# A change to a kernel

A Trainium2 kernel in raw Bass. Each change is traced through the code before it is run; then its result is given, and at the end why.

## The inputs

From the reference program:

~~~python
D_MODEL = 1024
BATCH = 1
SEQ = 256
DEPTH = 4
DEC_BATCH = 8
DEC_SEQ = 1
PAST_LEN = 256
PAGE_SIZE = 128
N_MIXERS = 3
N_RET_LAYERS = (DEPTH + 2) // 3
N_POOL_LAYERS = (DEPTH + 1) // 3
N_ATT_LAYERS = DEPTH // 3
RET_HEADS = 4
RET_DK = D_MODEL // RET_HEADS
RET_DV = 2 * D_MODEL // RET_HEADS
RET_CHUNK = 128
RET_IN = 2 * RET_HEADS * RET_DK + 2 * RET_HEADS * RET_DV
POOL_WINDOWS = (2, 4, 8, 16)
POOL_GROUPS = len(POOL_WINDOWS)
POOL_GW = D_MODEL // POOL_GROUPS
POOL_PREV = max(POOL_WINDOWS) - 1
ATT_GROUPS = ((128, 1), (512, 4), (2048, 16))
ATT_HEADS = 16
ATT_DH = D_MODEL // ATT_HEADS
ATT_IN = len(ATT_GROUPS) * 3 * ATT_HEADS * ATT_DH
FFN_HIDDEN = ((8 * D_MODEL + 3 * 256 - 1) // (3 * 256)) * 256
NORM_EPS = 1e-6
GN_EPS = 1e-5
NEG_INF = -1e30
kernel_name = 'hybrid_retention_pool_dilated_decoder_step'
_drawn_inputs = setup_inputs
def setup_inputs(seed: int = 0) -> dict:
    key = jax.random.key(seed)
    ks = jax.random.split(key, 16)
    d = D_MODEL
    def nrm(k, shape, scale=1.0):
        return jax.random.normal(k, shape, jnp.float32) * scale
    wb = [min(w, PAST_LEN) for (w, _) in ATT_GROUPS]
    return {
        'x_prompt': nrm(ks[0], (BATCH, SEQ, d)),
        'x_sample': nrm(ks[1], (DEC_BATCH, DEC_SEQ, d)),
        'state_ret': nrm(ks[2], (N_RET_LAYERS, DEC_BATCH, RET_HEADS, RET_DK, RET_DV)),
        'state_pool': nrm(ks[3], (N_POOL_LAYERS, DEC_BATCH, POOL_PREV, d)),
        'cache_kv_g0': nrm(ks[4], (N_ATT_LAYERS, DEC_BATCH, wb[0], 2, ATT_HEADS, ATT_DH)),
        'cache_kv_g1': nrm(ks[5], (N_ATT_LAYERS, DEC_BATCH, wb[1], 2, ATT_HEADS, ATT_DH)),
        'cache_kv_g2': nrm(ks[6], (N_ATT_LAYERS, DEC_BATCH, wb[2], 2, ATT_HEADS, ATT_DH)),
        'norm_gains': 1.0 + nrm(ks[7], (DEPTH, 4, d), 0.05),
        'w_in_ret': nrm(ks[8], (N_RET_LAYERS, d, RET_IN), d ** -0.5),
        'w_out_ret': nrm(ks[9], (N_RET_LAYERS, RET_HEADS * RET_DV, d), (RET_HEADS * RET_DV) ** -0.5),
        'w_grp_pool': nrm(ks[10], (N_POOL_LAYERS, POOL_GROUPS, POOL_GW, POOL_GW), POOL_GW ** -0.5),
        'scale_pool': 1.0 + nrm(ks[11], (N_POOL_LAYERS, d), 0.1),
        'w_in_attn': nrm(ks[12], (N_ATT_LAYERS, d, ATT_IN), d ** -0.5),
        'w_out_attn': nrm(ks[13], (N_ATT_LAYERS, d, d), d ** -0.5),
        'w_ffn_in': nrm(ks[14], (DEPTH, d, 2 * FFN_HIDDEN), d ** -0.5),
        'w_ffn_out': nrm(ks[15], (DEPTH, FFN_HIDDEN, d), FFN_HIDDEN ** -0.5),
    }
def setup_inputs(seed=0):
    import zlib
    import numpy as np
    out = dict(_drawn_inputs(seed))
    spreads = {}
    factors = {}
    for name, (base, spread) in spreads.items():
        noise = np.random.default_rng([zlib.crc32(name.encode()), seed]).standard_normal(out[name].shape)
        drawn = base * np.exp(spread * noise) if base else spread * noise
        out[name] = __import__('jax').numpy.asarray(drawn.astype(out[name].dtype))
    for name, factor in factors.items():
        out[name] = (out[name] * factor).astype(out[name].dtype)
    return out
~~~

## The kernel

This version passes the check below. Parts that the changes do not touch are left out, as marked.

~~~python
from contextlib import ExitStack
import numpy as np
import concourse.bass as bass
from concourse import mybir
F32 = mybir.dt.float32
F32R = mybir.dt.float32r
ALU = mybir.AluOpType
ACT = mybir.ActivationFunctionType
AX = mybir.AxisListType
P = 128
D = 1024
SEQ = 256
DECB = 8
T = SEQ + DECB
KD = D // P
DEPTH = 4
FFN = 2816
KF = FFN // P
RH, RDK, RDV = 4, 256, 512
AH, ADH = 16, 64
GROUPS = ((128, 1), (512, 4), (2048, 16))
WINDOWS = (2, 4, 8, 16)
PREV = 15
EPS_RMS, EPS_GN = 1e-6, 1e-5
GAMMA = [1.0 - 2.0 ** (-5 - h) for h in range(RH)]
UC = 256
UMAX = 8 * UC
RAW = 3
SPL = 3
ST = 5
FO_K = ((0, 6), (6, 11), (11, 17), (17, 22))
N_SUB = 2 * DEPTH
def slopes():
    n = len(GROUPS) * AH
    return (2.0 ** (-8.0 * np.arange(1, n + 1) / n)).reshape(len(GROUPS), AH)
# ... lines 36 to 56 left out
    at = 0
# ... lines 58 to 78 left out
RET_TAB = 2 * RH * P + RH + DECB
NEW_ROW = (96, 112, 80)
ATT_TAB = 3 * P + 6 * P + 2 * AH + 8 * DECB
def trunk(nc, io):
# ... lines 83 to 86 left out
    def rows(w):
        return w.rearrange("(k p) n -> p k n", p=P)
    units = []
    where = {}
    for sub in range(N_SUB):
# ... lines 92 to 116 left out
            wi, wo = rows(w_in_attn[0]), rows(w_out_attn[0])
            for quad in range(4):
                for g in range(3):
                    for kind in range(3):
                        c = (g * 3 + kind) * D + quad * UC
                        units.append(wi[:, :, c:c + UC])
            where[sub, "out"] = len(units)
            for p in range(4):
                units.append(wo[:, :, p * UC:(p + 1) * UC])
    NU = len(units)
    size = [int(np.prod(u.shape[1:])) for u in units]
    on_pool = []
    for sub in range(N_SUB):
        end = where[sub + 1, "in"] if sub + 1 < N_SUB else NU
        whole = sub % 2 == 0 and sub // 2 % 3 == 0
        after = sub % 2 == 1 and sub // 2 % 3 == 0
        pooled, next_pooled = sub == 2, sub == 3
        on_pool += [n == 0 if next_pooled and n < 2 else sub > 0 and u % 2 == 1 if n < 2 and not after else
                    u % 2 == 1 or ((whole or pooled) and n >= 2) or (after and n < 2)
                    for n, u in enumerate(range(where[sub, "in"], end))]
    lo_count = [sum(on_pool[v] == on_pool[u] for v in range(u + 1)) for u in range(NU)]
    pair_at = {}
    npair = 0
    for sub in range(N_SUB):
        pair_at[sub, "in"] = npair
        if sub % 2:
            npair += KF
        elif sub // 2 % 3 == 0:
            npair += 24
        elif sub // 2 % 3 == 2:
            npair += 36
        pair_at[sub, "out"] = npair
        npair += 4
    ret_subs = [s for s in range(0, N_SUB, 2) if s // 2 % 3 == 0]
    POOL_SUB, ATT_SUB = 2, 4
    def out_end(sub):
        return where[sub + 1, "in"] if sub + 1 < N_SUB else NU
    def x_at(sub, k):
        return 5 * (sub - 1) + (1, 2, 3, 3, 4, 4, 5, 5)[k]
    def gn_cols(h, late=False):
        if h < RH - 1:
            return slice(0, T)
        return slice(SEQ, T) if late else slice(0, SEQ)
    def gbase(sub):
        return KD * sub
    def sums_at(sub):
        return sub + 1 - (1 if sub > POOL_SUB else 0)
    ctx = ExitStack()
    with ctx:
        def sb(name, shape, dt=F32, stack=ctx):
            return stack.enter_context(nc.sbuf_tensor(name, shape, dt))
        def sem(name):
            return ctx.enter_context(nc.semaphore(name))
        acc = ctx.enter_context(nc.psum_tensor("acc", [P, 4, 512], F32))
        mix = ctx.enter_context(nc.psum_tensor("mix", [P, 4, 512], F32))
# ... lines 172 to 244 left out
        DT = tret[:, 0:RH * P].rearrange("p (h n) -> p h n", h=RH)
        XI = tret[:, RH * P:2 * RH * P].rearrange("p (h n) -> p h n", h=RH)
# ... lines 247 to 254 left out
        dP, dst = sq[0:32, 6, 0:UC], sq[0:32, 7, 2 * P:2 * P + 4]
# ... lines 256 to 260 left out
        TB = (tatt[:, 0:3 * P], tatt[:, 3 * P:9 * P])
        def round_at(n):
            m = n - 8
            return 8 * (m // 9) + m % 9 if 0 <= m < 36 and m % 9 < 8 else None
        def out_k_at(n):
            return {38: 0, 39: 1, 40: 2, 41: 3, 43: 4, 44: 5}.get(n)
        def scores_in(i):
            late = (pair_at[ATT_SUB, "out"] + 1) % 2
            wide_bank = mix[:, 2:4, :] if i <= 24 else acc[:, 2 * late:2 * late + 2, :]
            return wide_bank.rearrange("p b n -> p (b n)")
# ... lines 271 to 273 left out
        hi_split, lo_by_dve, lo_by_pool = sem("hi_split"), sem("lo_by_dve"), sem("lo_by_pool")
# ... lines 275 to 298 left out
            sem("gn_sum"), sem("gn_mu"), sem("gn_cent"), sem("gn_sq"), sem("gn_var"),
            sem("gn_std"), sem("gn_out"))
        ro_hi_ready, ro_lo_ready = sem("ro_hi_ready"), sem("ro_lo_ready")
        tab_pool, prev_in, pool_stored = sem("tab_pool"), sem("prev_in"), sem("pool_stored")
        prev_turned, prev_summed, prev_hi_ready, prev_lo_ready, pad_zeroed = (
            sem("prev_turned"), sem("prev_summed"), sem("prev_hi_ready"), sem("prev_lo_ready"), sem("pad_zeroed"))
        pooled, tail_ready, tail_turned, pout_ready = (
            sem("pooled"), sem("tail_ready"), sem("tail_turned"), sem("pout_ready"))
        tab_att, cache_zeroed, kc_in, vc_in = sem("tab_att"), sem("cache_zeroed"), sem("kc_in"), sem("vc_in")
        row_turned, row_evac, kv_stored = sem("row_turned"), sem("row_evac"), sem("kv_stored")
        new_k_in, new_v_in = sem("new_k_in"), sem("new_v_in")
        row_stored = [sem(f"row_stored{i}") for i in range(2)]
        srow_stored = [sem(f"srow_stored{i}") for i in range(2)]
        sc_done, sc_biased, max_ready, p_exp, rl_ready, p_ready = (
            sem("sc_done"), sem("sc_biased"), sem("max_ready"), sem("p_exp"), sem("rl_ready"), sem("p_ready"))
        pt_done, pt_ready, pv_done, pv_read = sem("pt_done"), sem("pt_ready"), sem("pv_done"), sem("pv_read")
        qr_turned, qs_hi, qs_ready, qsel_ready = sem("qr_turned"), sem("qs_hi"), sem("qs_ready"), sem("qsel_ready")
        q_staged = sem("q_staged")
        qb_done, qb_read, ds_ready, ds_turned, dmax_ready, dp_exp, dp_ready, dpt_done, dpt_ready, dpv_done, \
            dpv_read = (sem("qb_done"), sem("qb_read"), sem("ds_ready"), sem("ds_turned"), sem("dmax_ready"),
                        sem("dp_exp"), sem("dp_ready"), sem("dpt_done"), sem("dpt_ready"), sem("dpv_done"),
                        sem("dpv_read"))
        fin_turned, fin_by_act, fin_by_dve, stored = (
            sem("fin_turned"), sem("fin_by_act"), sem("fin_by_dve"), sem("stored"))
        block = ctx.enter_context(nc.Block())
        @block.sync
        def _(sp):
            def cache_part(quad, kv):
                buf, landed = ((kc, kc_in), (vc, vc_in))[kv]
                cols = slice(quad * UC, (quad + 1) * UC)
                v0 = cache0[0].rearrange("b w t h e -> w b t (h e)")[:, :, kv, cols]
                sp.dma_start(buf[:, :, 0, :], v0).then_inc(landed, 16)
                v1 = cache1[0].rearrange("b (w s) t h e -> w b s t (h e)", s=4)[:, :, 0, kv, cols]
                sp.dma_start(buf[0:64, :, 1, :], v1).then_inc(landed, 16)
                v2 = cache2[0].rearrange("b (w s) t h e -> w b s t (h e)", s=16)[:, :, 0, kv, cols]
                sp.dma_start(buf[64:80, :, 1, :], v2).then_inc(landed, 16)
            sp.dma_start(x_rows[:, :, 0:D // 2], x_half[:, :, 0:D // 2]).then_inc(in_x, 16)
            for u in range(NU):
                n = u - where[ATT_SUB, "in"]
                if n in (18, 27, 36):
                    sp.wait_ge(qb_read, 8 * (n // 9 - 1))
                    cache_part(n // 9 - 1, 0)
                if n in (22, 31, 40):
# ... lines 342 to 358 left out
        def _(act):
            A = nc.scalar.activation
            def hi(u):
                if u >= NU:
                    return
                act.wait_ge(raw_landed[u % RAW], 16 * (u // RAW + 1))
                if u >= SPL:
                    act.wait_ge(unit_done, u - SPL + 1)
                A(w_hi[:, u % SPL, 0:size[u]], raw[:, u % RAW, 0:size[u]], ACT.Copy).then_inc(hi_split, 1)
            def pre_norm(sub):
                kind = 0 if sub % 2 == 0 else 2
# ... lines 370 to 381 left out
                act.wait_ge(stat, 2 * sub + 1)
                A(std[:], mix[:, 0, 0:T], ACT.Sqrt, bias=eps_rms, scale=1.0 / D).then_inc(std_ready, 1)
            def post_gain(sub, p):
                kind = 1 if sub % 2 == 0 else 3
                for k in (2 * p, 2 * p + 1):
                    column = 17 if sub == POOL_SUB else 4 * (sub // 2) + kind
                    ins = A(y[:, k, :], y[:, k, :], ACT.Copy, scale=gains[:, k, column:column + 1])
                ins.then_inc(y_gained, 1)
# ... lines 390 to 404 left out
            def post_std(sub):
                act.wait_ge(stat, 2 * sub + 2)
                A(std[:], mix[:, 0, 0:T], ACT.Sqrt, bias=eps_rms, scale=1.0 / D).then_inc(std_ready, 1)
                act.wait_ge(acc_read, pair_at[sub, "out"] + 4)
                post_gain(sub, 3)
# ... lines 410 to 414 left out
            def first_norm():
                for k in range(KD):
                    act.wait_ge(init_read, k + 1)
                    A(g_hi[:, k, :], xT[:, k, :], ACT.Copy, scale=gains[:, k, 0:1]).then_inc(g_hi_ready, 1)
                    if k == 1:
                        hi(0)
                hi(1)
                for j in range(4):
                    A(sq[:, 2 * j:2 * j + 2, :], xT[:, 2 * j:2 * j + 2, :], ACT.Square).then_inc(x_squared, 1)
                hi(2)
                act.wait_ge(stat, 1)
                A(std[:], mix[:, 0, 0:T], ACT.Sqrt, bias=eps_rms, scale=1.0 / D).then_inc(std_ready, 1)
            def ret_mixer(sub):
                r = ret_subs.index(sub)
# ... lines 429 to 432 left out
                def st_view(t, n):
                    return t[r, n % 8, n // 8].rearrange("(k p) v -> p k v", p=P)
                loaded, grown = [0], [0]
                def load_to(end):
                    for n in range(loaded[0], min(end, 32)):
                        g = 32 * r + n
                        if g >= ST:
                            act.wait_ge(st_stored[g % ST], 16 * (g // ST))
                            act.wait_ge(qs_done, g - ST + 1)
                        act.dma_start(st[:, g % ST], st_view(state_ret, n)).then_inc(st_landed[g % ST], 16)
                        loaded[0] = n + 1
                def scale_to(end):
                    for n in range(grown[0], min(end, 32)):
                        g = 32 * r + n
                        act.wait_ge(st_landed[g % ST], 16 * (g // ST + 1))
                        A(st[:, g % ST], st[:, g % ST], ACT.Copy, scale=GAMMA[n // 8]).then_inc(st_scaled, 1)
                        grown[0] = n + 1
                def store(n):
                    g = 32 * r + n
                    act.wait_ge(st_updated, g + 1)
                    act.dma_start(st_view(ret_s, n), st[:, g % ST]).then_inc(st_stored[g % ST], 16)
                load_to(ST)
                def sample_rows(gh):
                    act.wait_ge(qs_done, 8 * (gh + 1))
                    A(o_rows[:], mix[:, 0, 0:P], ACT.Copy, scale=1.0 / 16).then_inc(o_rows_ready, 1)
                def sample_out(gh, par):
                    act.wait_ge(os_turned, gh + 1)
                    A(oT[:, par, :, SEQ:T], mix[:, 0, P:2 * P].rearrange("p (v r) -> p v r", v=4)[:, :, 0:DECB],
                      ACT.Copy).then_inc(os_ready, 1)
                def gn_square(h, late=False):
                    cols = gn_cols(h, late)
                    act.wait_ge(gn_cent, 5 * r + h + late + 1)
                    A(gsq[:, :, cols], oT[:, h % 2, :, cols], ACT.Square).then_inc(gn_sq, 1)
                def gn_sqrt(h, late=False):
                    cols = gn_cols(h, late)
                    act.wait_ge(gn_var, 5 * r + h + late + 1)
                    A(gstd[:, cols], mix[:, h // 3, cols], ACT.Sqrt, bias=eps_gn, scale=1.0 / RDV)\
                        .then_inc(gn_std, 1)
                def ro_split(h, late=False):
                    cols = gn_cols(h, late)
                    act.wait_ge(gn_out, 5 * r + h + late + 1)
                    A(ro_hi[:, 4 * h:4 * h + 4, cols], oT[:, h % 2, :, cols], ACT.Copy).then_inc(ro_hi_ready, 1)
                def gate_out(pb, s, par):
                    act.wait_ge(acc_read, pb + s + 1)
                    g2 = gT[:, par, 2 * (s - 4):2 * (s - 4) + 2, :]
                    A(g2, g2, ACT.Silu).then_inc(g_silu, 1)
# ... lines 479 to 575 left out
            def ffn(sub):
# ... lines 577 to 579 left out
                for j in range(KF // 2):
# ... lines 581 to 606 left out
                    act.wait_ge(hid_ready, n + 1)
                    A(h_hi[:, 2 * j:2 * j + 2, :], hid[:, j % 2], ACT.Copy).then_inc(h_hi_ready, 1)
                for p in range(4):
                    for j in range(4):
# ... lines 611 to 615 left out
            def pool_mixer(sub):
                for g in range(4):
                    act.wait_ge(pooled, g + 1)
                    for k in (2 * g, 2 * g + 1):
                        ins = A(sq[:, k, :], y[:, k, :], ACT.Square, scale=gains[:, k, 16:17])
# ... lines 621 to 628 left out
            def att_mixer(sub):
                u0, p0, uo = where[sub, "in"], pair_at[sub, "in"], where[sub, "out"]
                act.wait_ge(cache_zeroed, 2)
                act.dma_start(tatt[:], t_att).then_inc(tab_att, 16)
                def cache_part(quad, kv):
                    buf, landed = ((kc, kc_in), (vc, vc_in))[kv]
                    cols = slice(quad * UC, (quad + 1) * UC)
                    v0 = cache0[0].rearrange("b w t h e -> w b t (h e)")[:, :, kv, cols]
                    act.dma_start(buf[:, :, 0, :], v0).then_inc(landed, 16)
                    v1 = cache1[0].rearrange("b (w s) t h e -> w b s t (h e)", s=4)[:, :, 0, kv, cols]
                    act.dma_start(buf[0:64, :, 1, :], v1).then_inc(landed, 16)
                    v2 = cache2[0].rearrange("b (w s) t h e -> w b s t (h e)", s=16)[:, :, 0, kv, cols]
                    act.dma_start(buf[64:80, :, 1, :], v2).then_inc(landed, 16)
# ... lines 642 to 644 left out
                def row_out(n):
# ... lines 646 to 657 left out
                    A(dst, mix[:, 2, :].rearrange("p (c k) -> p c k", c=2), ACT.Copy)
                    A(srow[:, g, kv, :], mix[0:DECB, 3, 0:UC], ACT.Copy).then_inc(row_evac, 1)
                    act.wait_ge(row_evac, n + 1)
                    cols = slice(quad * UC, (quad + 1) * UC)
# ... lines 662 to 671 left out
                def exps(i):
                    n = 3 * P * (i % 2 + 1)
                    act.wait_ge(max_ready, i + 1)
                    A(sc[i % 2][:, 0:n], sc[i % 2][:, 0:n], ACT.Exp, bias=nmax[:, i % 2:i % 2 + 1],
                      accum_out=lsum[:, i % 2:i % 2 + 1]).then_inc(p_exp, 1)
                def scaled(i):
                    n = 3 * P * (i % 2 + 1)
                    act.wait_ge(rl_ready, i + 1)
                    A(sc[i % 2][:, 0:n], sc[i % 2][:, 0:n], ACT.Copy, scale=rl[:, i % 2:i % 2 + 1])\
                        .then_inc(p_ready, 1)
                def turned_out(i):
                    n = 3 * P * (i % 2 + 1)
                    act.wait_ge(pt_done, i + 1)
                    A(pT[:, 0:n], mix[:, 0:2, :].rearrange("p b n -> p (b n)")[:, 0:n], ACT.Copy)\
                        .then_inc(pt_ready, 1)
                def decode(quad, s):
                    if s == 0:
                        act.wait_ge(qr_turned, quad + 1)
                        A(qs[0:3 * DECB, :], mix[0:3 * DECB, 2, 0:UC], ACT.Copy).then_inc(qs_hi, 1)
                    if s <= 3:
                        act.wait_ge(tab_att, 16)
                        if quad or s:
                            act.wait_ge(qb_done, 8 * quad + 2 * s)
                        at = 9 * P + 2 * AH + 16 * s
                        A(qsel[:].rearrange("p b (j r) -> p (b j) r", j=8),
                          tatt[:, at:at + 16].unsqueeze(2).broadcast_to([P, 16, 16]), ACT.Copy).then_inc(qsel_ready, 1)
                    if s == 5:
                        act.wait_ge(dmax_ready, quad + 1)
                        A(dP, mix[0:32, 2, 0:2 * P], ACT.Exp, bias=dst[:, 0:1], accum_out=dst[:, 1:2])\
                            .then_inc(dp_exp, 1)
                def new_rows(quad, kv):
                    act.wait_ge(row_evac, 6 * quad + 5 + kv)
                    if quad:
                        if kv:
                            act.wait_ge(dpv_read, 2 * quad)
                        else:
                            act.wait_ge(qb_read, 8 * quad)
                    for g in range(3):
                        act.dma_start((kc, vc)[kv][NEW_ROW[g]:NEW_ROW[g] + 1, :, 1, :], srow[:, g, kv, :])\
                            .then_inc((new_k_in, new_v_in)[kv], 16)
                def ao_hi(k):
                    A(g_hi[:, k, :], y[:, k, :], ACT.Copy).then_inc(ao_hi_ready, 1)
                for n in range(36):
                    quad, s = n // 9, n % 9
                    if n:
                        hi(u0 + n + 2)
                    if quad:
                        decode(quad - 1, s)
                    if round_at(n - 1) is not None:
                        scaled(round_at(n - 1))
                    if n and (n - 1) % 3:
                        row_out(2 * ((n - 1) // 3) + (n - 1) % 3 - 1)
                    if s == 8:
                        new_rows(quad, 0)
                    if quad and s == 0:
                        new_rows(quad - 1, 1)
                    if round_at(n - 1) is not None:
                        turned_out(round_at(n - 1))
                    if round_at(n) is not None:
                        exps(round_at(n))
                scaled(24)
                row_out(23)
                for n in range(36, 45):
                    if round_at(n) is not None:
                        exps(round_at(n))
                    decode(3, n - 36)
                    if n == 36:
                        new_rows(3, 1)
                        act.wait_ge(unit_done, u0 + 36)
                        act.wait_ge(pv_read, 24)
                        act.wait_ge(dpv_read, 6)
                    if round_at(n) is not None:
                        scaled(round_at(n))
                    if 36 <= n < 42:
                        ao_hi(n - 36)
                    if round_at(n - 1) is not None:
                        turned_out(round_at(n - 1))
                    if n == 43:
                        hi(uo + 2)
                act.wait_ge(kv_stored, 16 * 12)
                act.wait_ge(pv_read, 32)
                act.wait_ge(dpv_read, 8)
                for k in (6, 7):
                    ao_hi(k)
                for p in range(4):
                    if p:
                        hi(uo + p + 2)
                    post_square(sub, p)
                for par in range(2):
                    act.wait_ge(row_stored[par], 16 * 6)
# ... lines 762 to 776 left out
            for half in range(2):
                cols = slice(512 * half, 512 * half + 512)
                act.wait_ge(fin_turned, 3 * half + 1)
                A(rows_out[:, 0, cols], mix[:, half, :], ACT.Copy).then_inc(fin_by_act, 1)
                act.wait_ge(fin_turned, 3 * half + 3)
                A(srows_out[:, cols], acc[0:DECB, half, :], ACT.Copy).then_inc(fin_by_act, 1)
        @block.vector
        def _(dve):
            TT, TS, STT = nc.vector.tensor_tensor, nc.vector.tensor_scalar, nc.vector.scalar_tensor_tensor
            steps = [0]
            def mark(ins):
                steps[0] += 1
                ins.then_inc(dve_step, 1)
                return steps[0]
            def link(ins):
                dve.wait_ge(dve_step, mark(ins))
            def wide(ap, n):
                return ap.unsqueeze(1).broadcast_to([ap.shape[0], n, ap.shape[-1]])
            def lo(u):
                if u >= NU or on_pool[u]:
                    return
                dve.wait_ge(hi_split, u + 1)
                TT(w_lo[:, u % SPL, 0:size[u]], raw[:, u % RAW, 0:size[u]],
                   w_hi[:, u % SPL, 0:size[u]].bitcast(F32), ALU.subtract).then_inc(lo_by_dve, 1)
            def pair_bank(pair):
                return acc[:, 2 * (pair % 2):2 * (pair % 2) + 2, 0:T]
            def g_rest(sub, k):
                if sub == N_SUB:
                    return
                kind = 0 if sub % 2 == 0 else 2
                dve.wait_ge(g_hi_ready, gbase(sub) + k + 1)
                STT(g_lo[:, k, :], xT[:, k, :],
                    gains[:, k, 4 * (sub // 2) + kind:4 * (sub // 2) + kind + 1],
                    g_hi[:, k, :].bitcast(F32), ALU.mult, ALU.subtract).then_inc(g_lo_ready, 1)
            def pre_sum(sub):
                if sub == POOL_SUB:
                    return
                dve.wait_ge(x_squared, 4 * sub + 2)
                link(TT(sq[:, 0:2, :], sq[:, 0:2, :], sq[:, 2:4, :], ALU.add))
            def pre_rest(sub):
                if sub != POOL_SUB:
                    dve.wait_ge(x_squared, 4 * sub + 3)
                    TT(sq[:, 0:2, :], sq[:, 0:2, :], sq[:, 4:6, :], ALU.add).then_inc(pre_summed, 1)
                if sub == 0:
                    lo(1)
                lo(where[sub, "in"] + 2)
                dve.wait_ge(std_ready, 2 * sub + 1)
                link(nc.vector.reciprocal(rstd_pre[:], std[:]))
            def post_evac(sub, p, u):
# ... lines 826 to 836 left out
                else:
                    src = mix[:, 2:4, 0:T] if p == 2 and sub in ret_subs else pair_bank(pair)
                    nc.vector.tensor_copy(y[:, 2 * p:2 * p + 2, :], src).then_inc(acc_read, 1)
                if p == 2:
                    dve.wait_ge(y_squared, 5 * sub + 2)
# ... lines 842 to 847 left out
                def scaled(a, b):
                    dve.wait_ge(y_gained, 4 * sub + a // 2 + 1)
                    done[a] = mark(TT(y[:, a:b, :], y[:, a:b, :], wide(rstd_post[:], b - a), ALU.mult))
                def added(a, b):
                    dve.wait_ge(dve_step, done[a])
                    TT(xT[:, a:b, :], xT[:, a:b, :], y[:, a:b, :], ALU.add).then_inc(x_new, 1)
# ... lines 854 to 874 left out
            for k in range(KD):
                dve.wait_ge(init_turned, k + 1)
                nc.vector.tensor_copy(gains[:, k, 0:17], mix[:, k % 4, T:T + 17])
                nc.vector.tensor_copy(xT[:, k, :], mix[:, k % 4, 0:T]).then_inc(init_read, 1)
                if k in (3, 4):
                    dve.wait_ge(init_read, k - 2)
# ... lines 881 to 890 left out
                def update(n):
                    g, b = 32 * r + n, n % 8
                    dve.wait_ge(vb_done, g + 1)
                    dve.wait_ge(st_scaled, g + 1)
                    for kt in range(2):
                        ins = STT(st[:, g % ST, kt, :], mix[:, 2, :], k_s[:, n // 8 % 2, kt, b:b + 1],
                                  st[:, g % ST, kt, :], ALU.mult, ALU.add)
                    ins.then_inc(st_updated, 1)
                def gn_first(h):
                    o, cols = oT[:, h % 2], gn_cols(h)
                    dve.wait_ge(o_ready, 2 * (RH * r + h) + 2)
                    if h < 3:
                        dve.wait_ge(os_ready, RH * r + h + 1)
                    TT(gsq[:, 0:2, cols], o[:, 0:2, cols], o[:, 2:4, cols], ALU.add).then_inc(gn_sum, 1)
                def gn_center(h, late=False):
                    cols = gn_cols(h, late)
                    o = oT[:, h % 2, :, cols]
                    dve.wait_ge(gn_mu, 5 * r + h + late + 1)
                    STT(o, wide(mix[:, h // 3, cols], 4), -1.0 / RDV, o, ALU.mult, ALU.add).then_inc(gn_cent, 1)
                def gn_inverse(h, late=False):
                    cols = gn_cols(h, late)
                    dve.wait_ge(gn_std, 5 * r + h + late + 1)
                    link(nc.vector.reciprocal(grstd[:, cols], gstd[:, cols]))
                def gn_last(h, late=False):
                    cols = gn_cols(h, late)
                    o = oT[:, h % 2, :, cols]
                    link(TT(o, o, wide(grstd[:, cols], 4), ALU.mult))
                    dve.wait_ge(g_silu, 2 * (RH * r + h) + 2)
                    TT(o, o, gT[:, h % 2, :, cols], ALU.mult).then_inc(gn_out, 1)
# ... lines 920 to 922 left out
                    def evac(s):
                        dst = (rq[:, par], rk[:], rv[:, 0], rv[:, 1], gT[:, par, 0:2, :], gT[:, par, 2:4, :])[s]
                        dve.wait_ge(unit_done, ub + s + 1)
                        TT(dst, pair_bank(pb + s), wide(rstd_pre[:], 2), ALU.mult).then_inc(acc_read, 1)
# ... lines 927 to 976 left out
            def prev_part(sub):
                lay = (sub + 1) // 2
                TT(gains[:, :, 17], gains[:, :, 16], gains[:, :, 4 * lay + 1], ALU.mult)
                dve.wait_ge(prev_turned, 1)
                for g, w in enumerate(WINDOWS):
                    back = mix[:, 1 + g // 2, (g % 2) * 240:(g % 2) * 240 + 240]\
                        .rearrange("p (k b s) -> p k b s", k=2, b=DECB)
                    ins = nc.vector.tensor_reduce(prev_sum[:, 2 * g:2 * g + 2, :], back[:, :, :, PREV + 1 - w:PREV],
                                                  AX.X, ALU.add)
                ins.then_inc(prev_summed, 1)
            def prev_rest():
                dve.wait_ge(prev_hi_ready, 1)
                for g, w in enumerate(WINDOWS):
                    ins = STT(prev_lo[:, 2 * g:2 * g + 2, :], prev_sum[:, 2 * g:2 * g + 2, :], 1.0 / w,
                              prev_hi[:, 2 * g:2 * g + 2, :].bitcast(F32), ALU.mult, ALU.subtract)
                ins.then_inc(prev_lo_ready, 1)
            def ffn(sub):
                lay = sub // 2
                u0, uo, p0 = where[sub, "in"], where[sub, "out"], pair_at[sub, "in"]
                for j in range(KF // 2):
# ... lines 997 to 1003 left out
                    dve.wait_ge(unit_done, u0 + 2 * j + 1)
                    TT(gate[:, j % 2], pair_bank(p0 + 2 * j), wide(rstd_pre[:], 2), ALU.mult).then_inc(acc_read, 1)
                    lo(u0 + 2 * j + 3)
                    dve.wait_ge(unit_done, u0 + 2 * j + 2)
                    if n:
                        dve.wait_ge(hid_ready, n)
                    TT(up[:], pair_bank(p0 + 2 * j + 1), wide(rstd_pre[:], 2), ALU.mult).then_inc(acc_read, 1)
                    dve.wait_ge(acc_read, p0 + 2 * j + 2)
                    dve.wait_ge(silu_done, n + 1)
                    if n >= 2:
                        dve.wait_ge(h_lo_ready, n - 1)
                    TT(hid[:, j % 2], up[:], silu_gate[:, j % 2], ALU.mult).then_inc(hid_ready, 1)
                for p in range(4):
                    for j in range(4):
                        lo(uo + 4 * p + j + 2)
                    post_evac(sub, p, uo + 4 * p + 3)
            def pool_mixer(sub):
                u0, p0 = where[sub, "in"], pair_at[sub, "out"]
                def evac(g):
                    w = WINDOWS[g]
                    banks = acc[:, 2 * ((p0 + g) % 2):2 * ((p0 + g) % 2) + 2, :]
                    dve.wait_ge(unit_done, u0 + g + 1)
                    if g >= 2:
                        dve.wait_ge(pooled, g - 1)
                        dve.wait_ge(acc_read, p0 + g - 1)
                    link(TT(pad[:, g % 2, :, 16:], banks[:, :, 0:T], wide(rstd_pre[:], 2), ALU.mult))
                    STT(y[:, 2 * g:2 * g + 2, SEQ:T], pad[:, g % 2, :, 16 + SEQ:], 1.0 / w - 1.0,
                        banks[:, :, T:T + DECB], ALU.mult, ALU.add).then_inc(acc_read, 1)
                def window(g):
                    w = WINDOWS[g]
                    src = pad[:, g % 2]
                    if g:
                        dve.wait_ge(pooled, g)
                    for level in range(g + 1):
                        sh, dst = 2 ** level, lev[:, level % 2]
                        link(TT(dst[:, :, 16:], src[:, :, 16:16 + SEQ], src[:, :, 16 - sh:16 + SEQ - sh], ALU.add))
                        src = dst
                    link(TT(src[:, :, 16:32], src[:, :, 16:32], wide(tpool[:, g, :], 2), ALU.mult))
                    STT(y[:, 2 * g:2 * g + 2, 0:SEQ], src[:, :, 16:], 1.0 / w, pad[:, g % 2, :, 16:16 + SEQ],
                        ALU.mult, ALU.subtract).then_inc(pooled, 1)
                dve.wait_ge(pad_zeroed, 1)
                dve.wait_ge(tab_pool, 16)
# ... lines 1046 to 1054 left out
                TT(tail[:], tail[:], gains[:, :, 4 * (sub // 2):4 * (sub // 2) + 1]
                   .broadcast_to([P, KD, PREV + DECB]), ALU.mult).then_inc(tail_ready, 1)
                for j in (3, 4, 5):
                    lo(u0 + j)
            def att_mixer(sub):
                u0, p0, uo = where[sub, "in"], pair_at[sub, "in"], where[sub, "out"]
                s_first = slopes()[0]
                def pv_evac(i):
                    quad, hh, c = i // 8, i % 8 // 2, i % 2
                    a = 64 * (hh % 2)
                    dve.wait_ge(pv_done, i + 1)
                    nc.vector.tensor_copy(y[a:a + 64, 2 * quad + hh // 2, c * P:(c + 1) * P],
                                          mix[a:a + 64, 1, 2 * P:3 * P]).then_inc(pv_read, 1)
                def biased(i):
                    quad, hh, c = i // 8, i % 8 // 2, i % 2
                    n = 3 * P * (c + 1)
                    if i == 0:
                        dve.wait_ge(tab_att, 16)
                    dve.wait_ge(sc_done, i + 1)
                    STT(sc[i % 2][:, 0:n], TB[c], -float(s_first[4 * quad + hh]), scores_in(i)[:, 0:n],
                        ALU.mult, ALU.add).then_inc(sc_biased, 1)
                    dve.wait_ge(sc_biased, i + 1)
                    nc.vector.tensor_reduce(nmax[:, i % 2:i % 2 + 1], sc[i % 2][:, 0:n], AX.X, ALU.max,
                                            negate=True).then_inc(max_ready, 1)
                def inverse(i):
                    dve.wait_ge(p_exp, i + 1)
                    nc.vector.reciprocal(rl[:, i % 2:i % 2 + 1], lsum[:, i % 2:i % 2 + 1]).then_inc(rl_ready, 1)
                def decode(q, s, parts=(0, 1)):
                    if s == 0 and 0 in parts:
# ... lines 1084 to 1089 left out
                    if 1 <= s <= 4:
                        for b in [2 * s - 2 + part for part in parts]:
                            dve.wait_ge(qb_done, 8 * q + b + 1)
                            TT(dprod, kc[:, b], mix[:, 2 + b % 2, :].rearrange("p (x n) -> p x n", x=2), ALU.mult)\
                                .then_inc(qb_read, 1)
                            dve.wait_ge(qb_read, 8 * q + b + 1)
                            link(nc.vector.tensor_reduce(dS[:, :, b, :],
                                                         dprod.rearrange("p x (h e) -> p x h e", h=4),
                                                         AX.X, ALU.add))
                    if s == 4 and 1 in parts:
                        TT(dS, dS, dbias[:, :, 4 * q:4 * q + 4].unsqueeze(2).broadcast_to([P, 2, DECB, 4]),
                           ALU.add).then_inc(ds_ready, 1)
                    if s == 5 and 0 in parts:
                        dve.wait_ge(ds_turned, q + 1)
                        nc.vector.tensor_reduce(dst[:, 0:1], mix[0:32, 2, 0:2 * P], AX.X, ALU.max, negate=True)\
                            .then_inc(dmax_ready, 1)
                    if s == 6 and 0 in parts:
                        dve.wait_ge(vc_in, 16 * 3 * (q + 1))
                        dve.wait_ge(new_v_in, 16 * 3 * (q + 1))
                        dve.wait_ge(dpt_done, q + 1)
                        nc.vector.tensor_copy(sq[:, 7, 64:128], mix[:, 3, 2 * P:2 * P + 64])\
                            .then_inc(dpt_ready, 1)
                def decode_end(q, s):
                    if s == 5:
                        dve.wait_ge(dp_exp, q + 1)
                        link(nc.vector.reciprocal(dst[:, 2:3], dst[:, 1:2]))
                        TS(dP, dP, dst[:, 2:3], None, ALU.mult).then_inc(dp_ready, 1)
                    if s == 7:
                        dve.wait_ge(dpv_done, 2 * q + 1)
                        nc.vector.tensor_copy(dprod, mix[:, 2, :].rearrange("p (x n) -> p x n", x=2))\
                            .then_inc(dpv_read, 1)
                    if s == 8:
                        dve.wait_ge(dpv_done, 2 * q + 2)
                        for half in range(2):
                            a = 64 * half
                            src = mix[a:a + 64, 3, :].rearrange("p (g t j r) -> p g t j r", g=2, t=2, j=4)
                            for t in range(2):
                                ins = nc.vector.tensor_copy(
                                    y[a:a + 64, 2 * q + t, SEQ:T].rearrange("p (g j) -> p g j", g=2),
                                    src[:, :, t, :, 2 * t + half])
                        ins.then_inc(dpv_read, 1)
                def ao_lo(k):
                    dve.wait_ge(ao_hi_ready, k + 1)
                    TT(g_lo[:, k, :], y[:, k, :], g_hi[:, k, :].bitcast(F32), ALU.subtract).then_inc(ao_lo_ready, 1)
                for n in range(36):
# ... lines 1135 to 1145 left out
                    if kind == 0:
                        STT(aq[:, par, g], pair_bank(p0 + n), ADH ** -0.5, wide(rstd_pre[:], 2),
                            ALU.mult, ALU.mult).then_inc(acc_read, 1)
                    else:
                        TT(ak[:, par, g] if kind == 1 else av, pair_bank(p0 + n),
                           wide(rstd_pre[:], 2), ALU.mult).then_inc(acc_read, 1)
                    if s == 7:
                        dve.wait_ge(acc_read, p0 + n)
# ... lines 1154 to 1194 left out
        def _(pool):
            TT = nc.gpsimd.tensor_tensor
            def lo(u):
                if u >= NU or not on_pool[u]:
                    return
                pool.wait_ge(hi_split, u + 1)
                TT(w_lo[:, u % SPL, 0:size[u]], raw[:, u % RAW, 0:size[u]],
                   w_hi[:, u % SPL, 0:size[u]].bitcast(F32), ALU.subtract).then_inc(lo_by_pool, 1)
            def ret_mixer(sub):
                r = ret_subs.index(sub)
                u0 = where[sub, "in"]
                if r:
                    pool.wait_ge(unit_done, u0)
                nc.gpsimd.memset(v_stack[:].bitcast(F32), 0.0).then_inc(stack_zeroed, 1)
                nc.gpsimd.memset(q_diag[:], 0.0).then_inc(q_zeroed, 1)
                def ro_lo_part(h):
                    cols = gn_cols(h)
                    pool.wait_ge(ro_hi_ready, 5 * r + h + 1)
                    TT(ro_lo[:, 4 * h:4 * h + 4, cols], oT[:, h % 2, :, cols],
                       ro_hi[:, 4 * h:4 * h + 4, cols].bitcast(F32), ALU.subtract).then_inc(ro_lo_ready, 1)
# ... lines 1215 to 1223 left out
            def ffn(sub):
                lay = sub // 2
                u0 = where[sub, "in"]
                for j in range(KF // 2):
                    lo(u0 + 2 * j + 2)
                    pool.wait_ge(h_hi_ready, (KF // 2) * lay + j + 1)
                    TT(h_lo[:, 2 * j:2 * j + 2, :], hid[:, j % 2], h_hi[:, 2 * j:2 * j + 2, :].bitcast(F32),
                       ALU.subtract).then_inc(h_lo_ready, 1)
                    lo(u0 + 2 * j + 3)
                    if sub == POOL_SUB - 1 and j == 2:
                        nc.gpsimd.memset(pad[:], 0.0)
                        nc.gpsimd.memset(lev[:], 0.0).then_inc(pad_zeroed, 1)
                for j in range(16):
                    lo(where[sub, "out"] + j + 2)
            lo(1)
            for sub in range(N_SUB):
                if sub % 2:
                    ffn(sub)
                elif sub == POOL_SUB:
                    for p in range(4):
                        lo(where[sub, "out"] + p + 2)
                elif sub == ATT_SUB:
                    pool.wait_ge(lo_by_pool, lo_count[where[sub, "in"] + 1])
                    pool.wait_ge(unit_done, where[sub, "in"])
                    nc.gpsimd.memset(qs[:].bitcast(F32), 0.0).then_inc(cache_zeroed, 1)
                    pool.wait_ge(cache_zeroed, 1)
                    nc.gpsimd.memset(kc[64:P, :, 1, :], 0.0)
                    nc.gpsimd.memset(vc[64:P, :, 1, :], 0.0).then_inc(cache_zeroed, 1)
                    pool.wait_ge(cache_zeroed, 1)
                    for n in range(36):
                        lo(where[sub, "in"] + n + 2)
                    for p in range(4):
                        lo(where[sub, "out"] + p + 2)
                else:
                    ret_mixer(sub)
        @block.tensor
        def _(pe):
            MM, TR = nc.tensor.matmul, nc.tensor.transpose
            def proj(u, pair, x_hi, x_lo, ks, first=True, last=True, ready=None, at=0,
                     done=1, between=(), banks=None):
                between = dict(enumerate(between))
                def part_over(j, k):
                    if k == len(ks) - 1 and ready is None and between.get(j):
                        between[j]()
                pe.wait_ge(hi_split, u + 1)
                if banks is None:
                    banks = [acc[:, 2 * (pair % 2) + t, 0:T] for t in range(2)]
# ... lines 1271 to 1331 left out
            def column_sums(parts, signal):
                for j, (src, wait) in enumerate(parts):
                    if wait:
                        pe.wait_ge(*wait)
                    ins = MM(mix[:, 0, 0:T], ones, src, start=(j == 0), stop=(j == len(parts) - 1))
                ins.then_inc(signal, 1)
            def pre_stat(sub):
                column_sums([(sq[:, 0, :], (pre_summed, sums_at(sub))), (sq[:, 1, :], None),
                             (sq[:, 6, :], (x_squared, 4 * sub + 4)), (sq[:, 7, :], None)], stat)
            def post_stat(sub):
                if sub == POOL_SUB:
                    column_sums([(sq[:, k, :], (y_squared, 5 * sub + (1, 1, 2, 2, 3, 3, 4, 5)[k])) for k in range(KD)],
                                stat)
                    pe.wait_ge(tail_ready, 1)
                    for k in range(KD):
                        ins = TR(mix[0:PREV + DECB, 2 + k // 4, (k % 4) * P:(k % 4 + 1) * P], tail[:, k, :], ident)
                    ins.then_inc(tail_turned, 1)
                    return
                column_sums([(sq[:, 0, :], (post_summed, sums_at(sub))), (sq[:, 1, :], None),
                             (sq[:, 6, :], (y_squared, 5 * sub + 4)), (sq[:, 7, :], (y_squared, 5 * sub + 5))], stat)
            KK = list(range(KD))
# ... lines 1353 to 1386 left out
                def spread(n):
                    g, gh = 32 * r + n, RH * r + n // 8
                    b = n % 8
                    if b == 0:
                        pe.wait_ge(sel_ready, r + 1)
                        pe.wait_ge(v_stack_ready, gh + 1)
                        pe.wait_ge(s1_ready, gh + 1)
                    if g:
                        pe.wait_ge(st_updated, g)
                    MM(mix[:, 2, :], sel[:, b:b + 1].broadcast_to([P, P]), v_stack[:],
                       start=True, stop=True).then_inc(vb_done, 1)
# ... lines 1398 to 1410 left out
                def turn_samples(gh):
                    pe.wait_ge(o_rows_ready, gh + 1)
                    TR(mix[:, 0, P:2 * P], o_rows[:], ident).then_inc(os_turned, 1)
                def sample(n):
                    if n % 8 >= 2:
                        query(n - 2)
                    spread(n)
                def gn_sum_of(h, late, src, signal):
                    cols = gn_cols(h, late)
                    tiles = src.shape[1]
                    for j in range(tiles):
                        ins = MM(mix[:, h // 3, cols], ones, src[:, j, cols], start=(j == 0), stop=(j == tiles - 1))
                    ins.then_inc(signal, 1)
                def gn_mean(h, late=False):
                    if h < 3 or late:
                        pe.wait_ge(os_ready, RH * r + h + 1)
                    if not late:
                        pe.wait_ge(gn_sum, RH * r + h + 1)
                    gn_sum_of(h, late, oT[:, h % 2] if late else gsq[:, 0:2], gn_mu)
                def gn_variance(h, late=False):
                    pe.wait_ge(gn_sq, 5 * r + h + late + 1)
                    gn_sum_of(h, late, gsq, gn_var)
# ... lines 1433 to 1511 left out
                def second(n, part):
                    sample(n)
                    part(3)
# ... lines 1515 to 1586 left out
                def banks_free():
                    if turned[0]:
                        pe.wait_ge(row_evac, turned[0])
                    if scored[0]:
                        pe.wait_ge(sc_biased, min(scored[0], 25))
                def decode_read(q, s):
                    if s == 0:
                        pe.wait_ge(qs_ready, q + 1)
                    elif s <= 4:
                        pe.wait_ge(qb_read, 8 * q + 2 * s)
                    elif s == 5:
                        pe.wait_ge(dp_exp, q + 1)
                    elif s == 6:
                        pe.wait_ge(dpt_ready, q + 1)
                    else:
                        pe.wait_ge(dpv_read, 2 * q + s - 6)
                def turn_rows(m):
                    quad, g, kind = m // 9, m % 9 // 3, m % 3
                    src = ak[:, quad % 2, g] if kind == 1 else av
                    pe.wait_ge(acc_read, p0 + m + 1)
                    banks_free()
                    for t in range(2):
                        for c in range(2):
                            TR(mix[:, 2, c * UC + t * P:c * UC + (t + 1) * P], src[:, t, c * P:(c + 1) * P], ident)
                        ins = TR(mix[0:DECB, 3, t * P:(t + 1) * P], src[:, t, SEQ:T], ident)
                    ins.then_inc(row_turned, 1)
                    turned[0] += 1
                def values(i):
                    quad, hh, c = i // 8, i % 8 // 2, i % 2
                    pe.wait_ge(pt_ready, i + 1)
                    if i:
                        pe.wait_ge(pv_read, i)
                    pe.wait_ge(row_evac, 6 * (quad + 1))
                    t = hh // 2
                    blocks = [(g, kb) for g in range(3) for kb in range(c + 1)]
                    for n, (g, kb) in enumerate(blocks):
                        ins = MM(mix[:, 1, 2 * P:3 * P], avrow[:, quad % 2, g, kb, t * P:(t + 1) * P],
                                 pT[:, n * P:(n + 1) * P], start=(n == 0), stop=(n == len(blocks) - 1))
                    ins.then_inc(pv_done, 1)
                def turn_probs(i):
                    n = 3 * (i % 2 + 1)
                    pe.wait_ge(p_ready, i + 1)
                    if i:
                        pe.wait_ge(pt_ready, i)
                    for j in range(n):
                        if j == 4:
                            pe.wait_ge(pv_read, i)
                        ins = TR(mix[:, j // 4, (j % 4) * P:(j % 4 + 1) * P], sc[i % 2][:, j * P:(j + 1) * P], ident)
                    ins.then_inc(pt_done, 1)
# ... lines 1636 to 1696 left out
                def ao_wait(k):
                    pe.wait_ge(ao_lo_ready, k + 1)
# ... lines 1699 to 1779 left out
_INS = ["x_prompt", "x_sample", "state_ret", "state_pool", "cache_kv_g0", "cache_kv_g1", "cache_kv_g2",
        "norm_gains", "w_in_ret", "w_out_ret", "w_grp_pool", "scale_pool", "w_in_attn", "w_out_attn",
        "w_ffn_in", "w_ffn_out"]
_OUTS = [(1, SEQ, D), (DECB, 1, D), (2, 1, RH, RDK, RDV), (2, DECB, RH, RDK, RDV), (1, 1, PREV, D),
         (1, DECB, PREV, D), (1, 1, 128, 2, AH, ADH), (1, DECB, 1, 2, AH, ADH), (1, 1, 256, 2, AH, ADH),
         (1, DECB, 1, 2, AH, ADH), (1, 1, 256, 2, AH, ADH), (1, DECB, 1, 2, AH, ADH)]
def kernel(**inputs):
# ... lines 1787 to 1792 left out
    for name, a in named:
        arrays[f"in_{name}_dram"] = a
        args.append(nc.dram_tensor(f"in_{name}_dram", a.shape, mybir.dt.from_np(a.dtype), kind="ExternalInput").ap())
    for i, shape in enumerate(_OUTS):
        args.append(nc.dram_tensor(f"out_{i}_dram", shape, F32, kind="ExternalOutput").ap())
# ... lines 1798 to 1801 left out
~~~

## The check

Each version is built for the chip and then run in the instruction-level simulator with its race detector on. The run must end, and the outputs must be finite and agree with the reference within bounds. A version can fail by a data race, a semaphore race, a deadlock, NaN or inf, wrong values, a read of memory that it has not written, or a refusal by the build. The simulator fills memory that was never written with NaN and refuses most reads of bytes that still belong to an earlier tile.

## Change 1, to the kernel above

~~~diff
--- before.py
+++ after.py
@@ -132,7 +132,7 @@
         after = sub % 2 == 1 and sub // 2 % 3 == 0
         pooled, next_pooled = sub == 2, sub == 3
         on_pool += [n == 0 if next_pooled and n < 2 else sub > 0 and u % 2 == 1 if n < 2 and not after else
-                    u % 2 == 1 or ((whole or pooled) and n >= 2) or (after and n < 2)
+                    u % 2 == 1 or ((whole or pooled or sub == 4) and n >= 2) or (after and n < 2)
                     for n, u in enumerate(range(where[sub, "in"], end))]
     lo_count = [sum(on_pool[v] == on_pool[u] for v in range(u + 1)) for u in range(NU)]
     pair_at = {}
@@ -314,9 +314,9 @@
         pt_done, pt_ready, pv_done, pv_read = sem("pt_done"), sem("pt_ready"), sem("pv_done"), sem("pv_read")
         qr_turned, qs_hi, qs_ready, qsel_ready = sem("qr_turned"), sem("qs_hi"), sem("qs_ready"), sem("qsel_ready")
         q_staged = sem("q_staged")
-        qb_done, qb_read, ds_ready, ds_turned, dmax_ready, dp_exp, dp_ready, dpt_done, dpt_ready, dpv_done, \
+        qb_done, qb_read, ds_ready, ds_turned, dmax_ready, dp_exp, drl_ready, dp_ready, dpt_done, dpt_ready, dpv_done, \
             dpv_read = (sem("qb_done"), sem("qb_read"), sem("ds_ready"), sem("ds_turned"), sem("dmax_ready"),
-                        sem("dp_exp"), sem("dp_ready"), sem("dpt_done"), sem("dpt_ready"), sem("dpv_done"),
+                        sem("dp_exp"), sem("drl_ready"), sem("dp_ready"), sem("dpt_done"), sem("dpt_ready"), sem("dpv_done"),
                         sem("dpv_read"))
         fin_turned, fin_by_act, fin_by_dve, stored = (
             sem("fin_turned"), sem("fin_by_act"), sem("fin_by_dve"), sem("stored"))
@@ -699,6 +699,10 @@
                         act.wait_ge(dmax_ready, quad + 1)
                         A(dP, mix[0:32, 2, 0:2 * P], ACT.Exp, bias=dst[:, 0:1], accum_out=dst[:, 1:2])\
                             .then_inc(dp_exp, 1)
+                def decode_scaled(quad, s):
+                    if s == 5:
+                        act.wait_ge(drl_ready, quad + 1)
+                        A(dP, dP, ACT.Copy, scale=dst[:, 2:3]).then_inc(dp_ready, 1)
                 def new_rows(quad, kv):
                     act.wait_ge(row_evac, 6 * quad + 5 + kv)
                     if quad:
@@ -727,6 +731,8 @@
                         new_rows(quad - 1, 1)
                     if round_at(n - 1) is not None:
                         turned_out(round_at(n - 1))
+                    if quad:
+                        decode_scaled(quad - 1, s)
                     if round_at(n) is not None:
                         exps(round_at(n))
                 scaled(24)
@@ -740,6 +746,7 @@
                         act.wait_ge(unit_done, u0 + 36)
                         act.wait_ge(pv_read, 24)
                         act.wait_ge(dpv_read, 6)
+                    decode_scaled(3, n - 36)
                     if round_at(n) is not None:
                         scaled(round_at(n))
                     if 36 <= n < 42:
@@ -1112,8 +1119,7 @@
                 def decode_end(q, s):
                     if s == 5:
                         dve.wait_ge(dp_exp, q + 1)
-                        link(nc.vector.reciprocal(dst[:, 2:3], dst[:, 1:2]))
-                        TS(dP, dP, dst[:, 2:3], None, ALU.mult).then_inc(dp_ready, 1)
+                        nc.vector.reciprocal(dst[:, 2:3], dst[:, 1:2]).then_inc(drl_ready, 1)
                     if s == 7:
                         dve.wait_ge(dpv_done, 2 * q + 1)
                         nc.vector.tensor_copy(dprod, mix[:, 2, :].rearrange("p (x n) -> p x n", x=2))\
@@ -1249,7 +1255,7 @@
                     pool.wait_ge(cache_zeroed, 1)
                     nc.gpsimd.memset(kc[64:P, :, 1, :], 0.0)
                     nc.gpsimd.memset(vc[64:P, :, 1, :], 0.0).then_inc(cache_zeroed, 1)
-                    pool.wait_ge(cache_zeroed, 1)
+                    pool.wait_ge(cache_zeroed, 2)
                     for n in range(36):
                         lo(where[sub, "in"] + n + 2)
                     for p in range(4):
~~~

### Trace

1. Hunks in order.
- `on_pool`: units of sub 4 with n >= 2 move from alternating engines to Pool. This touches `w_lo`, `raw`, `w_hi`, `lo_by_pool`, `lo_by_dve` and `lo_count`.
- A new semaphore `drl_ready`, inserted in the name list and in the tuple.
- ACT gains `decode_scaled`: at s == 5 it waits `drl_ready` and scales `dP` (`sq[0:32, 6, 0:256]`) by `dst[:, 2:3]` (`sq[0:32, 7, 258:259]`), incrementing `dp_ready`.
- Two calls: in the 36-trip loop after `turned_out` and before `exps`; in the tail before `scaled`.
- DVE drops the `link` and the `TS`; its reciprocal now increments `drl_ready`.
- Pool waits `cache_zeroed` 2 instead of 1.

2. Unit coverage. Sub 4 has 4*3*3 = 36 input units plus 4 output units, so n runs 0..39. Pool's first loop calls `lo(where + n + 2)` for n = 0..35, offsets 2..37. Its second loop calls `lo(where out + p + 2)`, offsets 38..41. Offsets 2..39 are therefore each visited once by Pool. Offsets 40 and 41 belong to sub 5 with its n < 2, whose rule is unchanged. DVE's `lo` returns on `on_pool[u]`, so no unit is split twice. No unit of sub 4 is lost.

3. Counts. Does `pool.wait_ge(lo_by_pool, lo_count[where[sub, "in"] + 1])` change? `lo_count[u]` counts v <= u only, and offset 1 has n < 2, so its value is the same as before. Later entries are recomputed from the new list, and Pool issues in ascending order. The readers in `proj` and the raw release by SP are left out. No printed line holds a constant tied to the old split.

4. Slot reuse. For an offset such as 10, Pool writes `w_lo[:, u % 3]`. It first waits `hi_split` u + 1, and `hi(u)` waited `unit_done` u - 2, so the last user, unit u - 3, is finished. Consecutive Pool splits write different slots. If DVE handled u - 3, as at the boundary, the same `unit_done` covers it, since PE consumed that slot. The operands are SBUF tensors that Pool already handles in odd units, and PSUM is not involved. Slower splitting costs time only.

5. Could Pool's serial order close a cycle? Pool reaches offset 2 after `unit_done >= where in`, meaning all earlier units are finished, and offsets 0 and 1 are split earlier in the preceding FFN loop (j = 14, 15 gives out + 16, out + 17). PE needs offset 2 only after 0 and 1. The memsets wait on nothing later. This closes.

6. `cache_zeroed`. The qs memset makes 1, the vc memset makes 2, and then Pool waits 2. Both increments precede the wait in Pool's own stream, so it is met. ACT's `wait_ge(cache_zeroed, 2)` is unaffected. The kc memset has no increment; the vc memset signals behind it, and both use the same partitions 64..127. Each core serves its own partitions in order by the Trainium skill's GPSIMD page, so the later completion covers the earlier one.

7. Data of the decode scaling, quad 0. ACT's Exp writes `dP` and `dst[:, 1:2]` and increments `dp_exp` to 1. DVE waits `dp_exp` 1, writes `dst[:, 2:3]` and increments `drl_ready` to 1. ACT waits `drl_ready` 1 and then reads both. Does the ACT-to-ACT read of `dP` need its own wait? The Trainium skill's Vector page warns that a same-engine read after write can be stale, for a ScalarE accumulator used as scale too. Here the Exp's completion was observed by DVE before `drl_ready` rose, so the chain orders it. The removed `link` guarded reciprocal before `TS` on DVE; the cross-engine semaphore replaces it.

8. Next quad. Can DVE overwrite `dst[:, 2:3]` while ACT reads it? DVE's reciprocal for q + 1 needs `dp_exp` q + 2, from an Exp queued on ACT behind the Copy; ScalarE is strict FIFO. Moreover DVE at s == 6 waits `dpt_done` q + 1, and that transpose consumes the scaled `dP`. DVE's s == 6 copy writes `sq[:, 7, 64:128]`, disjoint from columns 256..259. The next Exp waits `dmax_ready`, issued by DVE after `dpt_done`. Buffers are closed.

9. Legality and counts. An ACT Copy with a `[P, 1]` scale already appears in `scaled` with `rl`, and `dst` columns already serve ACT as bias and accumulator. The output is SBUF, in place, same partitions 0..31. `decode_scaled` fires at n = 14, 23, 32 with quads 0, 1, 2 and at n = 41 with quad 3: four increments of `dp_ready` and four of `drl_ready`, matching four `decode_end(q, 5)`. Name list and tuple have the same order, so no semaphore is swapped.

10. Deadlock in the main loop. At n = 14 ACT issues the Exp of the decode, then `scaled`, `row_out`, `turned_out`, then blocks for `drl_ready` before `exps(round_at(14))`, round 6. If DVE ran `inverse(6)` before `decode_end(0, 5)`, it would wait `p_exp` 7 and both would stop. DVE's order in that trip is left out.

11. Tail. At n = 41, m = 33 gives round 30. ACT does `exps(30)`, decode Exp, `decode_scaled`, then `scaled(30)`, and `turned_out(29)` later. `inverse(30)` before `decode_end` is harmless here, since `exps(30)` is already issued. A DVE wait on `pv_done` 30 or a PE dependence on `turned_out(29)` before `decode_end` would block. Those lines are left out too, so no cycle is shown.

12. PE's wait on `dp_ready` is hidden. Its count is unchanged, and PE's `decode_read` at s == 5 waits `dp_exp`, which ACT issues before the new block.

13. Weighing. No fault follows from the printed lines. The riskiest new access is ACT's read of `dP` and `dst[:, 2:3]`, closed by `act.wait_ge(drl_ready, quad + 1)` behind DVE's `dp_exp` wait. The residual risk is a three-engine cycle in the left-out order, which would be a deadlock. The forecast is a pass.

Verdict before the run: it passes the check (chance of passing: 78 in 100).

### Result

The version passed the check. It also gave the right result on a Trainium2 chip.

## Why change 1 passed

A near version failed with a data race:

~~~text
RaceCondition: Serialization hazard (Pool instruction with Q7 core 0 writing SBUF partitions 64-79 then Pool instruction with Q7 core 4 writing SBUF partitions 64-79): the earlier instruction is Pool instruction #111 and engine Pool is only synchronized with Pool instructions through #109 when the current instruction issues; two Q7 cores both reading, or both writing, the same 16 SBUF partitions at the same time can corrupt data and hang the Pool engine (seen on trn2 hardware). Make the Pool engine wait for the earlier instruction's completion before it issues the current one.
Earlier instruction:
[cut]
~~~

From that version to this one:

~~~diff
--- before.py
+++ after.py
@@ -1256,5 +1256,5 @@
                     nc.gpsimd.memset(kc[64:P, :, 1, :], 0.0)
                     nc.gpsimd.memset(vc[64:P, :, 1, :], 0.0).then_inc(cache_zeroed, 1)
-                    pool.wait_ge(cache_zeroed, 1)
+                    pool.wait_ge(cache_zeroed, 2)
                     for n in range(36):
                         lo(where[sub, "in"] + n + 2)
~~~

The risky place is Pool's handover from the half-partition memsets to its first full-height split. `kc[64:P, :, 1, :]` and `vc[64:P, :, 1, :]` start at partition 64, so there Q7 core 0 writes partitions 64-79. A split over all 128 partitions has core 4 write those same partitions. The message states the rule: two cores must not write the same 16 SBUF partitions at once, and Pool must wait for the earlier instruction's completion. Pool queue order gives no such wait.

`pool.wait_ge(cache_zeroed, 2)` needs the vc memset's own increment, so the splits issue only after it. In the near version `pool.wait_ge(cache_zeroed, 1)` was already met by the qs memset. The message fits: Pool was synchronized only through #109, likely the qs memset, and the earlier instruction #111 is likely the vc memset. The later one is likely the split of offset 2.

The near version had that split on Pool because of `sub == 4` with `n >= 2`. In the original kernel the same wait of 1 stood. Offset 2 was then likely DVE's, by parity; the full unit list is left out. Pool's next split, offset 3, waited on `hi_split`, which ACT raises only after its own `act.wait_ge(cache_zeroed, 2)`.

The trace in hindsight. Step 6 decided the wait of 2, but only as a count that is met and as memset against memset. It never asked what the wait protects: the vc memset, core 0 on partitions 64-79, against the next split, core 4 on the same ones. Step 5 passed over the same handover, looking only for a cycle. So the pass was forecast without closing the riskiest place. Steps 7 to 9 soundly close the new ACT scaling of `dP`. Steps 10 to 12 rested on left-out DVE and PE order; the result settles that no deadlock arises there, and the right result on a chip agrees. Step 3 left the `proj` counts open; the pass settles them too.

To carry over. When work moves onto Pool, check that its first instruction after one with a different start partition waits for that one's own completion, since the Q7 cores are counted from each operand's start; a wait that an earlier increment already meets, or protection that came through another engine for a later unit, does not serve.
